# A change to a kernel

A Trainium2 kernel in Tile. Each change is traced through the code before it is run; then its result is given, and at the end why.

## The inputs

From the reference program:

~~~python
D_MODEL = 1024
BATCH = 1
SEQ = 512
DEPTH = 1
DEC_BATCH = 8
DEC_SEQ = 4
PAST_LEN = 4096
PAGE_SIZE = 128
LRU_WIDTH = D_MODEL // 2
LRU_HEADS = 8
LRU_HEAD_DIM = LRU_WIDTH // LRU_HEADS
LRU_CONV = 4
LRU_C = 8.0
SC_WIDTH = D_MODEL // 2
SC_CONV = 3
SSM_WIDTH = D_MODEL // 2
SSM_GROUP = 16
SSM_GROUPS = SSM_WIDTH // SSM_GROUP
SSM_STATE = 64
N_BRANCH = 3
D_FF = 4 * D_MODEL
N_IN = 2 * LRU_WIDTH + 3 * SC_WIDTH + SSM_WIDTH + N_BRANCH * D_MODEL
SPLITS = [LRU_WIDTH, 2 * LRU_WIDTH, 2 * LRU_WIDTH + SC_WIDTH, 2 * LRU_WIDTH + 2 * SC_WIDTH,
          2 * LRU_WIDTH + 3 * SC_WIDTH, 2 * LRU_WIDTH + 3 * SC_WIDTH + SSM_WIDTH]
ALPHA = (2 * DEPTH) ** 0.25
BETA = (8 * DEPTH) ** -0.25
LN_EPS = 1e-5
kernel_name = "hybrid_rglru_shortconv_s5_step"
F32 = jnp.float32
_first_inputs = setup_inputs
_narrow_inputs = setup_inputs
~~~

The reference program's inputs, by name, type and shape:

~~~text
x_prompt: float32 [1, 512, 1024]
x_sample: float32 [8, 4, 1024]
state_lru_conv: float32 [1, 8, 3, 512]
state_lru_h: float32 [1, 8, 512]
state_sconv: float32 [1, 8, 2, 512]
state_ssm_re: float32 [1, 8, 32, 64]
state_ssm_im: float32 [1, 8, 32, 64]
w_in: float32 [1, 1024, 6144]
conv_a_w: float32 [1, 4, 512]
conv_a_b: float32 [1, 512]
gate_x_w: float32 [1, 8, 64, 64]
gate_x_b: float32 [1, 512]
gate_a_w: float32 [1, 8, 64, 64]
gate_a_b: float32 [1, 512]
lru_lambda: float32 [1, 512]
conv_b_w: float32 [1, 3, 512]
ssm_a_re: float32 [1, 32, 64]
ssm_a_im: float32 [1, 32, 64]
ssm_log_dt: float32 [1, 32, 64]
ssm_b_re: float32 [1, 32, 64, 16]
ssm_b_im: float32 [1, 32, 64, 16]
ssm_c_re: float32 [1, 32, 16, 64]
ssm_c_im: float32 [1, 32, 16, 64]
ssm_d: float32 [1, 512]
glu_w: float32 [1, 512, 512]
glu_b: float32 [1, 512]
proj_a: float32 [1, 512, 1024]
proj_b: float32 [1, 512, 1024]
proj_c: float32 [1, 512, 1024]
w_out: float32 [1, 1024, 1024]
ln1_g: float32 [1, 1024]
ln1_b: float32 [1, 1024]
mlp_up: float32 [1, 1024, 4096]
mlp_down: float32 [1, 4096, 1024]
ln2_g: float32 [1, 1024]
ln2_b: float32 [1, 1024]
~~~

## The kernel

This version passes the check below. Parts that the changes do not touch are left out, as marked.

~~~python
import math
from contextlib import ExitStack
import numpy as np
import concourse.bass as bass
import concourse.tile as tile
from concourse import mybir
from concourse._compat import with_exitstack
from concourse.masks import make_identity
F32 = mybir.dt.float32
F32R = mybir.dt.float32r
I32 = mybir.dt.int32
AF = mybir.ActivationFunctionType
ALU = mybir.AluOpType
MUL, ADD, SUB = ALU.mult, ALU.add, ALU.subtract
D = 1024
NB, NS = 8, 4
TS = NB * NS
TP = 512
T = TS + TP
H2 = T // 2
HA = TS + TP // 2
HB = TP // 2
KT = D // 128
NCH = T // 4
ALPHA = 2.0 ** 0.25
EPS = 1e-5
MAGIC = 12582912.0
DFF = 4096
NG = DFF // 512
RAHEAD = 2
W2 = 1
AH1 = 4
CP = {}
# ... lines 34 to 39 left out
NCP = _o
ST = {"lc": 0, "lh": 108, "sc": 144, "sr": 216, "si": 360}
NST = 504
def z_blocks():
    us = [20, 21, 22, 23]
    xy = [b for c in range(4) for b in (c, 4 + c)]
    sb = [8, 9, 10, 11]
    cs = [b for c in range(4) for b in (12 + c, 16 + c)]
    return us, xy, sb, cs
@with_exitstack
def kernel_body(ctx: ExitStack, tc: tile.TileContext, I, O):
    nc = tc.nc
    V, S, G, PE = nc.vector, nc.scalar, nc.gpsimd, nc.tensor
    const = ctx.enter_context(tc.tile_pool(name="const", bufs=1))
    slot = ctx.enter_context(tc.tile_pool(name="slot", bufs=14))
    rawp = ctx.enter_context(tc.tile_pool(name="rawp", bufs=3))
    wp = ctx.enter_context(tc.tile_pool(name="wp", bufs=4))
    tp_ = ctx.enter_context(tc.tile_pool(name="tmp", bufs=4))
    small = ctx.enter_context(tc.tile_pool(name="small", bufs=6))
    psb = ctx.enter_context(tc.tile_pool(name="psb", bufs=4, space=bass.MemoryType.PSUM))
    ph1 = ExitStack()
    s1 = ph1.enter_context(tc.tile_pool(name="s1", bufs=1))
    s2 = ph1.enter_context(tc.tile_pool(name="s2", bufs=2))
    def stile(dt=F32, shape=(128, 4, T), name="s"):
        return slot.tile(list(shape), dt, tag="s", name=name)
    def ttile(n=T, name="t"):
        return tp_.tile([128, n], F32, tag="t", name=name)
    def big():
        return psb.tile([128, 2, 512], F32, tag="big", name="big")
    def flat(ps):
        return ps[:, :, 0:H2]
    def two(ap):
        return ap.rearrange("p (h n) -> p h n", h=2)
    NSUB = I["w"].shape[0]
    wst = {"raw": 0, "sub": 0, "r": {}, "hl": {}, "wp2": None, "cnt": -1, "ahead": 2}
    def w_load(i):
        r = rawp.tile([128, 1024], F32, tag="raw", name="raw")
        nc.sync.dma_start(out=r, in_=I["w"][i])
        wst["r"][i] = r
    def w_raw(i):
        while wst["raw"] <= min(i + RAHEAD, NSUB - 1):
            w_load(wst["raw"])
            wst["raw"] += 1
    def w_split(i):
        w_raw(i)
        r = wst["r"].pop(i)
        pool = wp
        if wst["wp2"] is not None:
            wst["cnt"] += 1
            if wst["cnt"] % (4 + W2) >= 4:
                pool = wst["wp2"]
        h = pool.tile([128, 1024], F32R, tag="wh", name="wh")
        l = pool.tile([128, 1024], F32R, tag="wl", name="wl")
        S.copy(h, r)
        V.tensor_tensor(l, r, h.bitcast(F32), op=SUB)
        wst["hl"][i] = (h, l)
    def wget(i, ahead=None):
        ahead = wst["ahead"] if ahead is None else ahead
        while wst["sub"] <= min(i + ahead, NSUB - 1):
            w_split(wst["sub"])
            wst["sub"] += 1
        return wst["hl"].pop(i)
    cur = [0]
    def wnext(ahead=None):
        r = wget(cur[0], ahead)
        cur[0] += 1
        return r
    def mm3(pairs, first, last, wh, wl, xh, xl):
        for oi, (w, x) in enumerate(((wh, xh), (wh, xl), (wl, xh))):
            for out, a, b in pairs:
                PE.matmul(out, w, x[:, a:b], start=first and oi == 0, stop=last and oi == 2)
    HALVES = ((0, H2), (H2, T))
    PHALVES = ((0, HA), (HA, T))
    def outs_flat(ps):
        return [(ps[:, h, 0:H2], h * H2, (h + 1) * H2) for h in range(2)]
    def outs_p(ps):
        return [(ps[:, 0, 0:HA], 0, HA), (ps[:, 1, TS:HA], HA, T)]
    warm = const.tile([128, 1], F32, name="warm")
    V.memset(warm, 0.0)
    S.activation(warm, warm, AF.Tanh)
    xr = [stile(name="xraw") for _ in range(2)]
    xh = [stile(F32R, name="xh") for _ in range(2)]
    xl = [stile(F32R, name="xl") for _ in range(2)]
    cp = const.tile([128, NCP], F32, name="cp")
    gw = const.tile([128, 2, 4, 128], F32, name="gw")
    def C(n, a=0, b=None):
        o, w = CP[n]
        return cp[:, o + a:o + (w if b is None else b)]
    st = const.tile([128, NST], F32, name="st")
    st_lc = st[:, 0:108].rearrange("p (c b k) -> p c b k", c=4, b=9)
# ... lines 130 to 133 left out
    UW = 384
    wu = {}
    for q in range(4):
        r = rawp.tile([128, 1024], F32, tag="raw", name="raw")
        if q == 0:
            for e in range(2):
                nc.sync.dma_start(out=xr[0][:, e], in_=I["xT"][:, e])
                nc.sync.dma_start(out=r[:, e * UW:(e + 1) * UW], in_=I["w"][q, :, e * UW:(e + 1) * UW])
        else:
            nc.sync.dma_start(out=xr[q // 2][:, 2 * (q % 2):2 * (q % 2) + 2], in_=I["xT"][:, 2 * q:2 * q + 2])
            nc.sync.dma_start(out=r[:, 0:2 * UW], in_=I["w"][q, :, 0:2 * UW])
        h = wp.tile([128, 1024], F32R, tag="wh", name="wh")
        l = wp.tile([128, 1024], F32R, tag="wl", name="wl")
        for e in range(2):
            k = 2 * q + e
            xv, xhv, xlv = (t[k // 4][:, k % 4] for t in (xr, xh, xl))
            ws = slice(e * UW, (e + 1) * UW)
            S.copy(xhv, xv)
            V.tensor_copy(h[:, ws], r[:, ws])
            V.tensor_tensor(l[:, ws], r[:, ws], h[:, ws].bitcast(F32), op=SUB)
            V.tensor_tensor(xlv, xv, xhv.bitcast(F32), op=SUB)
        wu[q] = (h, l)
    wst["raw"] = wst["sub"] = cur[0] = 4
    nc.sync.dma_start(out=cp, in_=I["cp"])
    nc.sync.dma_start(out=gw, in_=I["gw"])
    ident = const.tile([128, 128], F32, name="ident")
    make_identity(nc, ident)
    def X(k):
        return xh[k // 4][:, k % 4], xl[k // 4][:, k % 4]
    U = stile(shape=(128, 16, NCH), name="U")
    us_t = stile(shape=(128, 4, 4, NCH), name="us_t")
    def us_evac(ct, ps):
        for h in range(2):
            src = ps[:, h, 0:H2].rearrange("p (n s) -> p s n", s=4)
            dst = us_t[:, ct, :, h * (NCH // 2):(h + 1) * (NCH // 2)]
            (S.copy if h else V.tensor_copy)(dst, src)
    ups = [big() for _ in range(3)]
    for q in range(4):
        h, l = wu[q]
        for k2 in range(2):
            k = 2 * q + k2
            a, b = X(k)
            for ct in range(3):
                sl = slice(k2 * UW + ct * 128, k2 * UW + ct * 128 + 128)
                mm3(outs_flat(ups[ct]), k == 0, k == KT - 1, h[:, sl], l[:, sl], a, b)
    for ct in range(3):
        us_evac(ct, ups[ct])
    def tt(e, o, a, b, op):
        e.tensor_tensor(o, a, b, op=op)
    def ts(e, o, a, s0, s1_, op0, op1=None):
        if op1 is None:
            e.tensor_scalar(o, a, s0, None, op0=op0)
        else:
            e.tensor_scalar(o, a, s0, s1_, op0=op0, op1=op1)
    def ptile(n, name, dt=F32):
        return const.tile([128, n], dt, name=name)
    scr = {"o": 0}
    def stemp(n):
        o = scr["o"]
        scr["o"] += n
        return scr["t"][:, o:o + n]
    def precise_exp(dst, v, n, name):
        k = stemp(n)
        r = stemp(n)
        ii = ptile(n, name + "i", I32)
        ts(V, r, v, -87.0, 88.0, ALU.max, ALU.min)
        ts(V, k, r, 1.4426950408889634, MAGIC, MUL, ADD)
        ts(V, k, k, MAGIC, None, SUB)
        V.scalar_tensor_tensor(r, k, -0.693359375, r, op0=MUL, op1=ADD)
        V.scalar_tensor_tensor(r, k, 2.12194440e-4, r, op0=MUL, op1=ADD)
        cs = [1.0 / math.factorial(i) for i in range(8)]
        ts(V, dst, r, cs[7], cs[6], MUL, ADD)
        for c in cs[5::-1]:
            tt(V, dst, dst, r, MUL)
            ts(V, dst, dst, c, None, ADD)
        ts(V, ii, k, 127.0, 8388608.0, ADD, MUL)
        tt(V, dst, dst, ii.bitcast(F32), MUL)
    P = {}
    def params():
        scr["t"] = stile(shape=(128, 2176), name="scr")
        ev = stemp(20)
        ex = stemp(20)
        V.tensor_copy(ev[:, 0:16], C("ldt"))
        V.scalar_tensor_tensor(ev[:, 16:20], C("lam"), -1.0, C("lam"), op0=MUL, op1=ALU.min)
        precise_exp(ex, ev, 20, "e0")
        step, e = ex[:, 0:16], ex[:, 16:20]
# ... lines 220 to 232 left out
        V.scalar_tensor_tensor(sp, sp, 2.0, sq, op0=MUL, op1=ADD)
# ... lines 234 to 251 left out
        ts(V, kk, angf, 2.0 / math.pi, MAGIC, MUL, ADD)
        ts(V, kk, kk, MAGIC, None, SUB)
        c1 = float(np.float32(int(math.pi / 2 * 2048) / 2048.0))
        c2_ = math.pi / 2 - c1
# ... lines 256 to 261 left out
        sn = const.tile([128, 8, 16], F32, name="sn")
        cn = const.tile([128, 8, 16], F32, name="cn")
# ... lines 264 to 292 left out
        A_r = const.tile([128, 16, 4], F32, name="A_r")
        A_i = const.tile([128, 16, 4], F32, name="A_i")
        F_r = const.tile([128, 16, 4], F32, name="F_r")
        F_i = const.tile([128, 16, 4], F32, name="F_i")
        u1, u2 = stemp(16), stemp(16)
        def cmul(orr, oi, ar, ai, br, bi):
            tt(V, u1, ar, br, MUL)
            tt(V, u2, ai, bi, MUL)
            tt(V, orr, u1, u2, SUB)
            tt(V, u1, ar, bi, MUL)
            tt(V, u2, ai, br, MUL)
            tt(V, oi, u1, u2, ADD)
# ... lines 305 to 351 left out
    Y = stile(shape=(128, 16, NCH), name="Y")
    zc = stile(shape=(128, 4, 4, NCH), name="zc")
    SU = {}
    ssr = const.tile([128, 16, NB], F32, name="ssr")
    ssi = const.tile([128, 16, NB], F32, name="ssi")
    def ssm_pre(u):
        j0 = 2 * u
        bc = s1.tile([128, 2, 4, 32], F32, tag="bc", name="bc", bufs=2)
        nc.sync.dma_start(out=bc, in_=I["bc"][:, j0:j0 + 2])
        wt = s1.tile([128, 2, 2, 4, 32], F32, tag="wt", name="wt")
        oo = s2.tile([128, 2, 2, 4, 32], F32, tag="oo", name="oo")
        t1 = s1.tile([128, 2, 4, 32], F32, tag="xc", name="sp1")
        t2 = s1.tile([128, 2, 4, 32], F32, tag="xd", name="sp2")
        nci = s2.tile([128, 2, 32], F32, tag="nci", name="nci")
        sh = [128, 2, 4, 32]
        def cb(x):
            return x[:, j0:j0 + 2].unsqueeze(3).to_broadcast(sh)
        def bb(i):
            return bc[:, :, i].unsqueeze(2).to_broadcast(sh)
# ... lines 371 to 386 left out
    def ssm_a(u):
        q = SU[u]
        wt, bc, nci = q["wt"], q["bc"], q["nci"]
        pb = big()
# ... lines 391 to 395 left out
        W = s1.tile([128, 2, 2, 128], F32, tag="W", name="W")
# ... lines 397 to 401 left out
        M = s1.tile([128, 2, 128], F32, tag="M", name="M")
# ... lines 403 to 414 left out
    def ssm_b(u):
        q = SU[u]
        W = q["W"]
        j0 = 2 * u
        sps = []
        pb = big()
# ... lines 421 to 427 left out
        sr, si = sps[0][:, :, NB:], sps[1][:, :, NB:]
        er, ei = P["E_r"][:, j0:j0 + 2], P["E_i"][:, j0:j0 + 2]
        X_ = s1.tile([128, 2, 2, 128], F32, tag="X", name="X")
        a = s1.tile([128, 2, 128], F32, tag="xa", name="xa")
        b = s1.tile([128, 2, 128], F32, tag="xb", name="xb")
        c = s1.tile([128, 2, 128], F32, tag="xc", name="xc")
        d = s1.tile([128, 2, 128], F32, tag="xd", name="xd")
# ... lines 435 to 444 left out
        HP = s2.tile([128, 2, 2, 137], F32, tag="HP", name="HP")
# ... lines 446 to 457 left out
    def ssm_c(u):
        q = SU.pop(u)
        M, oo, HP = q["M"], q["oo"], q["HP"]
        b = big()
        y = b[:, 0, 0:2 * NCH].rearrange("p (j n) -> p j n", j=2)
        for j in range(2):
            PE.matmul(y[:, j], M[:, j], U[:, 2 * u + j], start=True, stop=False)
            PE.matmul(y[:, j], oo[:, 0, j].rearrange("p s c -> p (s c)"), HP[:, 0, j, 0:NCH], start=False, stop=False)
            PE.matmul(y[:, j], oo[:, 1, j].rearrange("p s c -> p (s c)"), HP[:, 1, j, 0:NCH], start=False, stop=True)
        S.activation(Y[:, 2 * u:2 * u + 2], y, AF.Gelu_apprx_tanh)
    def z_move(jj):
        for s in range(4):
            nc.sync.dma_start(out=zc[32 * jj:32 * jj + 32, :, s], in_=Y[32 * s:32 * s + 32, jj:16:4])
    def ssm_state():
# ... lines 472 to 475 left out
        a = s1.tile([128, 16, NB], F32, tag="xa", name="fa")
        b = s1.tile([128, 16, NB], F32, tag="xb", name="fb")
# ... lines 478 to 485 left out
    def z_tile(outs):
        h, l = wnext()
        for k in range(KT):
            a, b = X(k)
            sl = slice(k * 128, k * 128 + 128)
            mm3(outs, k == 0, k == KT - 1, h[:, sl], l[:, sl], a, b)
    ps = big()
# ... lines 493 to 495 left out
    def u_move(jj):
        for sx in range(4):
            nc.sync.dma_start(out=U[32 * sx:32 * sx + 32, jj:16:4], in_=us_t[32 * jj:32 * jj + 32, :, sx])
    SL, SH_, SSC = C("slc"), C("slh"), C("ssc")
# ... lines 500 to 503 left out
    def a_conv(ct, ps):
# ... lines 505 to 512 left out
        def w(k):
            return C("caw", 4 * k + ct, 4 * k + ct + 1)
        acc = ttile(568, "cacc")
        V.tensor_scalar(acc, xp[:, 0:568], w(0), C("cab", ct, ct + 1), op0=MUL, op1=ADD)
        for k in (1, 2):
            V.scalar_tensor_tensor(acc, xp[:, k:568 + k], w(k), acc, op0=MUL, op1=ADD)
        xc = ttile(T, "xc")
        V.scalar_tensor_tensor(xc[:, 0:TS].rearrange("p (b s) -> p b s", b=NB), xs[:, :, 3:7], w(3),
                               acc[:, 0:56].rearrange("p (b k) -> p b k", b=NB)[:, :, 0:4], op0=MUL, op1=ADD)
        V.scalar_tensor_tensor(xc[:, TS:T], xp[:, 59:571], w(3), acc[:, 56:568], op0=MUL, op1=ADD)
        xcs[ct] = xc
    def a_gate(ct):
        xc = xcs.pop(ct)
        hb, c2 = P["hb"], P["c2"]
        tx = ttile(T, "tx")
        for g in range(2):
            ps = big()
            for o, a, b in outs_flat(ps):
                PE.matmul(o, gw[:, g, ct], xc[:, a:b], start=True, stop=True)
            if g == 0:
                S.activation(two(tx), flat(ps), AF.Tanh, bias=hb[:, ct:ct + 1], scale=0.5)
                V.scalar_tensor_tensor(bx[:, ct], tx, 1.0, xc, op0=ADD, op1=MUL)
            else:
                ta = ttile(T, "ta")
                S.activation(two(ta), flat(ps), AF.Tanh, bias=hb[:, 4 + ct:5 + ct], scale=0.5)
                S.activation(aT[:, ct], ta, AF.Tanh, bias=c2[:, ct:ct + 1], scale=c2[:, ct:ct + 1])
    AQ = {}
    def a_sqrt():
        AQ["q"] = stile(name="q")
        S.activation(AQ["q"], aT, AF.Sqrt, scale=-1.0)
    def a_coef(ct):
        r = ttile(T, "r")
        ts(G, r, aT[:, ct], -1.0, 1.0, MUL, ADD)
        V.reciprocal(r, r)
        ts(G, aT[:, ct], r, 2.0, -1.0, MUL, ADD)
        tt(V, r, r, AQ["q"][:, ct], MUL)
        tt(V, bx[:, ct], bx[:, ct], r, MUL)
    def a_scan():
        tm = s1.tile([128, 4, NB], F32, tag="tm", name="tm")
        prev = C("slh").rearrange("p (c b) -> p c b", c=4)
        for s in range(4):
            tt(V, tm, aT[:, :, s:TS:4], prev, MUL)
            prev = bx[:, :, s:TS:4]
            tt(V, prev, tm, prev, ADD)
        S.copy(st_lh[:, :, 0:NB], prev)
        for ct in range(4):
            V.tensor_tensor_scan(bx[:, ct, TS:T], aT[:, ct, TS:T], bx[:, ct, TS:T], 0.0, op0=MUL, op1=ADD)
        S.copy(st_lh[:, :, NB:NB + 1], bx[:, :, T - 1:T])
        AQ["ah"], AQ["al"] = stile(F32R, name="ah"), stile(F32R, name="al")
    def a_out(ct):
        ah, al = AQ["ah"], AQ["al"]
        tt(V, gy[:, ct], gy[:, ct], bx[:, ct], MUL)
        S.copy(ah[:, ct], gy[:, ct])
        tt(V, al[:, ct], gy[:, ct], ah[:, ct].bitcast(F32), SUB)
    side = {}
    def at(i, f, *a):
        side.setdefault(i, []).append((f, a))
    def run_side(i):
        for f, a in side.pop(i, []):
            f(*a)
    U0 = 13
# ... lines 574 to 590 left out
    for ct in range(4):
        ps = big()
        z_tile(outs_p(ps))
        a_conv(ct, ps)
        run_side(ti)
        ti += 1
        ps = big()
        z_tile(outs_flat(ps))
        S.activation(two(gy[:, ct]), flat(ps), AF.Gelu_apprx_tanh)
        run_side(ti)
        ti += 1
    sbt = stile(name="sbt")
    for ct in range(4):
        ps = big()
        z_tile(outs_flat(ps))
        S.copy(two(sbt[:, ct]), flat(ps))
        run_side(ti)
        ti += 1
    bh, bl = stile(F32R, name="bh"), stile(F32R, name="bl")
    for ct in range(4):
        ps = big()
        z_tile(outs_p(ps))
        sc = ttile(T, "sc")
        S.copy(sc[:, 0:TS], ps[:, 0, 0:TS])
        S.copy(two(sc[:, TS:T]), ps[:, :, TS:HA])
        run_side(ti)
        ti += 1
        ps = big()
        z_tile(outs_p(ps))
        up = ttile(562, "up")
        us_ = up[:, 0:48].rearrange("p (b k) -> p b k", b=NB)
        V.tensor_copy(us_[:, :, 0:2], SSC[:, 16 * ct:16 * ct + 16].rearrange("p (b k) -> p b k", b=NB))
        V.memset(up[:, 48:50], 0.0)
        tt(V, us_[:, :, 2:6], ps[:, 0, 0:TS].rearrange("p (b s) -> p b s", b=NB),
           sc[:, 0:TS].rearrange("p (b s) -> p b s", b=NB), MUL)
        tt(V, two(up[:, 50:562]), ps[:, :, TS:HA], two(sc[:, TS:T]), MUL)
        S.copy(st_sc[:, ct, 0:NB], us_[:, :, 4:6])
        S.copy(st_sc[:, ct, NB], up[:, 560:562])
        def w(k):
            return C("cbw", 4 * k + ct, 4 * k + ct + 1)
        acc = ttile(560, "bacc")
        V.tensor_scalar(acc, up[:, 0:560], w(0), None, op0=MUL)
        V.scalar_tensor_tensor(acc, up[:, 1:561], w(1), acc, op0=MUL, op1=ADD)
        vv = ttile(T, "vv")
        V.scalar_tensor_tensor(vv[:, 0:TS].rearrange("p (b s) -> p b s", b=NB), us_[:, :, 2:6], w(2),
                               acc[:, 0:48].rearrange("p (b k) -> p b k", b=NB)[:, :, 0:4], op0=MUL, op1=ADD)
        V.scalar_tensor_tensor(vv[:, TS:T], up[:, 50:562], w(2), acc[:, 48:560], op0=MUL, op1=ADD)
        tt(V, vv, vv, sbt[:, ct], MUL)
        S.copy(bh[:, ct], vv)
        tt(V, bl[:, ct], vv, bh[:, ct].bitcast(F32), SUB)
        run_side(ti)
        ti += 1
    m = [stile(name="m") for _ in range(2)]
    def k4(ps_outs, W, c, kh, kl):
        h, l = W
        for k in range(4):
            sl = slice(k * 256 + c * 128, k * 256 + c * 128 + 128)
            mm3(ps_outs, k == 0, k == 3, h[:, sl], l[:, sl], kh[:, k], kl[:, k])
    def merge(kh, kl, first, out=None):
        nonlocal ti
        W = None
        for mt in range(8):
            g = big()
            z_tile(outs_flat(g))
            if mt % 2 == 0:
                W = wnext()
            p = big()
            k4(outs_flat(p), W, mt % 2, kh, kl)
            th = ttile(T, "th")
            S.activation(two(th), flat(g), AF.Tanh, scale=0.5)
            dst = m[mt // 4][:, mt % 4]
            if first:
                V.scalar_tensor_tensor(two(dst), two(th), 1.0, flat(p), op0=ADD, op1=MUL)
            else:
                V.scalar_tensor_tensor(two(th), two(th), 1.0, flat(p), op0=ADD, op1=MUL)
                tt(G if out is None else V, dst, dst, th, ADD)
            if out is not None:
                hd, ld = (t[mt // 4][:, mt % 4] for t in out)
                S.mul(hd, dst, 0.5)
                V.scalar_tensor_tensor(ld, dst, 0.5, hd.bitcast(F32), op0=MUL, op1=SUB)
            run_side(ti)
            ti += 1
    merge(bh, bl, True)
    merge(AQ["ah"], AQ["al"], False)
    for i in sorted(side):
        run_side(i)
    ph1.close()
    wst["wp2"] = ctx.enter_context(tc.tile_pool(name="wp2", bufs=W2))
    wst["ahead"] = 2 + W2
    zf = zc.rearrange("p c s n -> p c (s n)")
    zh, zl = stile(F32R, name="zh"), stile(F32R, name="zl")
    for ct in range(4):
        S.copy(zh[:, ct], zf[:, ct])
        tt(V, zl[:, ct], zf[:, ct], zh[:, ct].bitcast(F32), SUB)
    ch, cl = stile(F32R, name="ch"), stile(F32R, name="cl")
    W = None
    for ct in range(4):
        if ct % 2 == 0:
            W = wnext()
        ps = big()
        k4(outs_flat(ps), W, ct % 2, zh, zl)
        th = ttile(T, "th")
        S.activation(two(th), flat(ps), AF.Tanh, bias=P["hb"][:, 8 + ct:9 + ct], scale=0.5)
        V.scalar_tensor_tensor(th, th, 1.0, zf[:, ct], op0=ADD, op1=MUL)
        tv = th.rearrange("p (s n) -> p n s", s=4)
        cv, dv = (t[:, ct].rearrange("p (n s) -> p n s", s=4) for t in (ch, cl))
        S.mul(cv, tv, 0.5)
        V.scalar_tensor_tensor(dv, tv, 0.5, cv.bitcast(F32), op0=MUL, op1=SUB)
    mh = [stile(F32R, name="mh") for _ in range(2)]
    ml = [stile(F32R, name="ml") for _ in range(2)]
    merge(ch, cl, False, (mh, ml))
    nc.sync.dma_start(out=O["st"], in_=st)
    x1 = [stile(name="x1") for _ in range(2)]
    for a in range(2):
        nc.sync.dma_start(out=x1[a][:, :, 0:HA], in_=I["xT"][:, 4 * a:4 * a + 4, 0:HA])
    xtok = stile(shape=(128, 2, 1024), name="xtok")
    nc.sync.dma_start(out=xtok, in_=I["xB"].rearrange("(t p) d -> p t d", t=2))
    x1h = [stile(F32R, name="x1h") for _ in range(2)]
    x1l = [stile(F32R, name="x1l") for _ in range(2)]
    def pair_ap(t, mp, a, b):
        return t[mp // 2][:, 2 * (mp % 2):2 * (mp % 2) + 2, a:b]
    TOK = ((0, 32), (32, 160), (160, 288), (288, 416), (416, 544))
    L = {}
    epst = const.tile([128, 1], F32, name="epst")
    V.memset(epst, EPS)
    l1g = const.tile([128, 8], F32, name="l1g")
    ts(V, l1g, C("l1g"), -0.5, None, MUL)
    def ln_T(t):
        c0, c1 = TOK[t]
        n = c1 - c0
        tp = big()
        for ft in range(8):
            o = 128 * (ft % 4)
            PE.transpose(tp[0:n, ft // 4, o:o + 128], x1[ft // 4][:, ft % 4, c0:c1], ident)
        bs = small.tile([128, 2, 6], F32, tag="bs", name="bs")
        for h in range(2):
            V.bn_stats(bs[0:n, h], tp[0:n, h])
        L[t] = [n, tp, bs]
    def ln_rstd(n, bs):
        mv = small.tile([128, 2], F32, tag="mv", name="mv")
        V.bn_aggr(mv[0:n], bs[0:n])
        rs = small.tile([128, 4], F32, tag="rs", name="rs")
        v, y, q, nm = (rs[0:n, i:i + 1] for i in range(4))
        mu = mv[0:n, 0:1]
        S.activation(y, mv[0:n, 1:2], AF.Sqrt, bias=epst[0:n])
        ts(V, v, mv[0:n, 1:2], EPS, None, ADD)
        V.reciprocal(y, y)
        V.scalar_tensor_tensor(q, y, v, y, op0=MUL, op1=MUL)
        V.scalar_tensor_tensor(y, q, 3.0, y, op0=SUB, op1=MUL)
        return mu, y, nm
    def ln1_N(t):
        n, tp, bs = L[t]
        mu, y, nm = ln_rstd(n, bs)
        V.scalar_tensor_tensor(nm, mu, -1.0, y, op0=MUL, op1=MUL)
        xn = stile(shape=(128, 2, 512), name="xn")
        S.activation(xn[0:n], tp[0:n], AF.Identity, bias=nm, scale=y)
        L[t] = [n, xn]
    def ln1_B(t):
        n, xn = L.pop(t)
        c0, c1 = TOK[t]
        tq = big()
        for ft in range(8):
            o = 128 * (ft % 4)
            PE.transpose(tq[:, ft // 4, o:o + n], xn[0:n, ft // 4, o:o + 128], ident[0:n, 0:n])
        for ft in range(8):
            o = 128 * (ft % 4)
            dst, src = x1[ft // 4][:, ft % 4, c0:c1], tq[:, ft // 4, o:o + n]
            if ft % 2:
                S.activation(dst, src, AF.Identity, bias=C("l1b", ft, ft + 1), scale=l1g[:, ft:ft + 1])
            else:
                V.tensor_scalar(dst, src, l1g[:, ft:ft + 1], C("l1b", ft, ft + 1), op0=MUL, op1=ADD)
        for a in range(2):
            S.copy(x1h[a][:, :, c0:c1], x1[a][:, :, c0:c1])
            tt(G, x1l[a][:, :, c0:c1], x1[a][:, :, c0:c1], x1h[a][:, :, c0:c1].bitcast(F32), SUB)
    def kmm(outs, W, nk, kw, c, xs, k0, K):
        h, l = W
        for k in range(nk):
            sl = slice(k * kw + c, k * kw + c + 128)
            kk = k0 + k
            mm3(outs, kk == 0, kk == K - 1, h[:, sl], l[:, sl], xs[0][kk // 4][:, kk % 4], xs[1][kk // 4][:, kk % 4])
    def tokmm(out, W, xs, k0, K, c0, first):
        h, l = W
        for k in range(2):
            kk = k0 + k
            xa, xb = (x[kk // 4][:, kk % 4, c0:c0 + 128] for x in xs)
            sl = slice(512 * k, 512 * k + 512)
            for oi, (x, w) in enumerate(((xa, h), (xa, l), (xb, h))):
                PE.matmul(out, x, w[:, sl], start=first and kk == 0 and oi == 0, stop=kk == K - 1 and oi == 2)
    def wo_A():
        for mp in range(4):
            ps = big()
            for e in range(2):
                kmm([(ps[:, e, 0:HA], 0, HA)], wnext(), KT, 128, 0, (mh, ml), 0, KT)
            r = pair_ap(x1, mp, 0, HA)
            V.scalar_tensor_tensor(r, r, ALPHA, ps[:, :, 0:HA], op0=MUL, op1=ADD)
    bsB = [small.tile([128, 2, 6], F32, tag="bs", name="bs") for _ in range(2)]
    wob = {}
    def wo_B(i):
        c, q = divmod(i, 4)
        if q == 0:
            wob[c] = big()
        W = wnext()
        for t in range(2):
            tokmm(wob[c][:, t], W, (mh, ml), 2 * q, KT, HA + 128 * t, True)
        if q == 3:
            for t in range(2):
                r = xtok[:, t, 512 * c:512 * c + 512]
                V.scalar_tensor_tensor(r, r, ALPHA, wob[c][:, t], op0=MUL, op1=ADD)
                V.bn_stats(bsB[t][:, c], r)
            if c == 1:
                for t in range(2):
                    L[3 + t] = [128, xtok[:, t].rearrange("p (h n) -> p h n", h=2), bsB[t]]
    wo_A()
    wst["ahead"] = AH1
    sides = {0: [(ln_T, 0), (ln1_N, 0), (ln_T, 1), (ln1_N, 1)], 1: [(ln_T, 2), (ln1_N, 2)], 2: [(ln1_B, 0)],
             3: [(ln1_B, 1)], 4: [(ln1_B, 2)]}
    for i in range(8):
        wo_B(i)
        for f, a in sides.get(i, []):
            f(a)
    gb = stile(shape=(128, 2, 1024), name="gb")
    nc.sync.dma_start(out=gb, in_=I["ln2"].partition_broadcast(128))
    ts(G, gb[:, 0], gb[:, 0], -0.5, None, MUL)
    fs = {}
    def up_tile(g, f, lo, hi):
        if g not in fs:
            fs[g] = ([stile(F32R, name="fh")], [stile(F32R, name="fl")])
        fh, fl = fs[g][0][0], fs[g][1][0]
        ps = big()
        t = ttile(T, "rl")
        tv = t[:, 0:hi - lo]
        if hi - lo == T:
            kmm(outs_flat(ps), wnext(), KT, 128, 0, (x1h, x1l), 0, KT)
            S.activation(two(tv), flat(ps), AF.Relu)
        else:
            kmm([(ps[:, 0, 0:hi - lo], lo, hi)], wnext(), KT, 128, 0, (x1h, x1l), 0, KT)
            S.activation(tv, ps[:, 0, 0:hi - lo], AF.Relu)
        tt(V, tv, tv, tv, MUL)
        S.copy(fh[:, f, lo:hi], tv)
        tt(V, fl[:, f, lo:hi], tv, fh[:, f, lo:hi].bitcast(F32), SUB)
    def down(g):
        for mp in range(4):
            W = wnext()
            for e in range(2):
                ps = big()
                kmm(outs_flat(ps), W, 4, 256, 128 * e, fs[g], 0, 4)
                dst = two(x1[mp // 2][:, 2 * (mp % 2) + e])
                V.scalar_tensor_tensor(dst, dst, ALPHA if g == 0 else 1.0, flat(ps), op0=MUL, op1=ADD)
        fs.pop(g)
    sides = {0: [(ln1_N, 3), (ln1_N, 4)], 3: [(ln1_B, 3)], 4: [(ln1_B, 4)]}
    for i in range(8):
        up_tile(i // 4, i % 4, 0, HA)
        for f, a in sides.get(i, []):
            f(a)
    wst["ahead"] = 2 + W2
    for i in range(8):
        up_tile(i // 4, i % 4, HA, T)
    for g in range(2, NG):
        down(g - 2)
        for f in range(4):
            up_tile(g, f, 0, T)
    def downh(Ws, g, a, b, ln=()):
        n = b - a
        for mp in range(4):
            ps = big()
            for e in range(2):
                kmm([(ps[:, e, 0:n], a, b)], Ws[mp], 4, 256, 128 * e, fs[g], 0, 4)
            r = pair_ap(x1, mp, a, b)
            V.tensor_tensor(r, r, ps[:, :, 0:n], op=ADD)
            if mp < len(ln):
                ln_T(ln[mp])
                ln2_N(ln[mp])
    def ln2_N(t):
        n, *tp, bs = L.pop(t)
        if len(tp) == 1:
            tp = (tp[0][0:n, 0], tp[0][0:n, 1]) if t == 0 else tp[0]
        c0, c1 = TOK[t]
        mu, y, nm = ln_rstd(n, bs)
        if t in (1, 2):
            V.scalar_tensor_tensor(nm, mu, -1.0, y, op0=MUL, op1=MUL)
        yo = stile(shape=(128, 2, 512), name="yo")
        if t in (1, 2):
            S.activation(yo[0:n], tp[0:n], AF.Identity, bias=nm, scale=y)
            tt(G, yo[0:n], yo[0:n], gb[0:n, 0].rearrange("p (h n) -> p h n", h=2), MUL)
            tt(G, yo[0:n], yo[0:n], gb[0:n, 1].rearrange("p (h n) -> p h n", h=2), ADD)
            nc.gpsimd.dma_start(out=O["y"][c0:c1], in_=yo[0:n].rearrange("p h n -> p (h n)"))
        else:
            for h in range(2):
                v = yo[0:n, h]
                V.scalar_tensor_tensor(v, tp[h], mu, gb[0:n, 0, 512 * h:512 * h + 512], op0=SUB, op1=MUL)
                V.scalar_tensor_tensor(v, v, y, gb[0:n, 1, 512 * h:512 * h + 512], op0=MUL, op1=ADD)
                nc.sync.dma_start(out=O["y"][c0:c1, 512 * h:512 * h + 512], in_=v)
    def wslot():
        i = cur[0]
        cur[0] += 1
        assert wst["sub"] == i
        w_raw(i)
        wst["sub"] += 1
        r = wst["r"].pop(i)
        t = stile(F32R, shape=(128, 2, 1024), name="w7")
        S.copy(t[:, 0], r)
        V.tensor_tensor(t[:, 1], r, t[:, 0].bitcast(F32), op=SUB)
        return t[:, 0], t[:, 1]
    def toklast(out, c, c0):
        for e in range(2):
            h, l = W7[2 * c + e]
            for k in range(4):
                xa, xb = (x[0][:, k, c0:c0 + 128] for x in fs[g7])
                sl = slice(256 * k, 256 * k + 256)
                for oi, (x, w) in enumerate(((xa, h), (xa, l), (xb, h))):
                    PE.matmul(out[:, 256 * e:256 * e + 256], x, w[:, sl], start=False, stop=e == 1 and k == 3 and oi == 2)
    g6, g7 = NG - 2, NG - 1
    W6 = [wnext(0) for _ in range(4)]
    downh(W6, g6, 0, HA)
    W7 = [wslot() for _ in range(4)]
    downh(W7, g7, 0, HA)
    downh(W6, g6, HA, T, (1, 2, 0))
    for t in (3, 4):
        c0, c1 = TOK[t]
        ps = [big() for _ in range(2)]
        bs = small.tile([128, 2, 6], F32, tag="bs", name="bs")
        for c in range(2):
            for ft in range(4):
                PE.matmul(ps[c][:, 0, 128 * ft:128 * ft + 128], x1[c][:, ft, c0:c1], ident, start=ft == 0, stop=False)
            toklast(ps[c][:, 0], c, c0)
            V.bn_stats(bs[:, c], ps[c][:, 0])
        L[t] = [128, ps[0][:, 0], ps[1][:, 0], bs]
        ln2_N(t)
def _layout(i):
    f = np.float32
    def A(n):
        return np.asarray(i[n], dtype=f)
    x = np.concatenate([A("x_sample").reshape(TS, D), A("x_prompt").reshape(TP, D)], axis=0)
    xT = x.T.reshape(KT, 128, T).transpose(1, 0, 2)
    w_in = A("w_in")[0]
    def k8(w, cols):
        return w[:, cols].reshape(8, 128, -1).transpose(1, 0, 2).reshape(128, -1)
    def blk(w, b):
        return k8(w, slice(128 * b, 128 * b + 128))
    def k4(w, c):
        return w[:, 256 * c:256 * c + 256].reshape(4, 128, 256).transpose(1, 0, 2).reshape(128, 1024)
    us, xy, sb, cs = z_blocks()
    subs = []
    u3 = w_in[:, 128 * us[0]:128 * us[0] + 384].reshape(4, 2, 128, 384).transpose(0, 2, 1, 3).reshape(4, 128, 768)
    for q in range(4):
        subs.append(np.concatenate([u3[q], np.zeros((128, 256), f)], axis=1))
    subs.append(blk(w_in, us[3]))
    for b in xy + sb + cs:
        subs.append(blk(w_in, b))
    pj = {"a": A("proj_a")[0], "b": A("proj_b")[0], "c": A("proj_c")[0]}
    def merge(base, p):
        for mt in range(8):
            subs.append(blk(w_in, base + mt))
            if mt % 2 == 0:
                subs.append(k4(p, mt // 2))
    merge(32, pj["b"])
    merge(24, pj["a"])
    glu = A("glu_w")[0]
    for c in range(2):
        subs.append(k4(glu, c))
    merge(40, pj["c"])
    wo = A("w_out")[0]
    for b in range(8):
        subs.append(blk(wo, b))
    for c in range(2):
        for q in range(4):
            t = wo[256 * q:256 * q + 256, 512 * c:512 * c + 512]
            subs.append(t.reshape(2, 128, 512).transpose(1, 0, 2).reshape(128, 1024))
    mu, md = A("mlp_up")[0], A("mlp_down")[0]
    def ups(g):
        for b in range(4):
            subs.append(blk(mu, 4 * g + b))
    def downs(g):
        for c in range(4):
            subs.append(k4(md[512 * g:512 * g + 512], c))
    for _ in range(2):
        ups(0)
        ups(1)
    for g in range(2, NG):
        downs(g - 2)
        ups(g)
    downs(NG - 2)
    downs(NG - 1)
    w = np.stack(subs)
    def fm(v):
        return v.reshape(-1, 128).T
    def gp(v):
        return v.reshape(16, 128).T
    cols = {
        "caw": np.concatenate([fm(A("conv_a_w")[0, k]) for k in range(4)], axis=1),
        "cab": fm(A("conv_a_b")[0]), "gxb": fm(A("gate_x_b")[0]), "gab": fm(A("gate_a_b")[0]),
        "lam": fm(A("lru_lambda")[0]),
        "cbw": np.concatenate([fm(A("conv_b_w")[0, k]) for k in range(3)], axis=1),
        "glb": fm(A("glu_b")[0]), "l1g": fm(A("ln1_g")[0]), "l1b": fm(A("ln1_b")[0]),
        "slc": A("state_lru_conv")[0].reshape(NB, 3, 4, 128).transpose(3, 2, 0, 1).reshape(128, 96),
        "slh": A("state_lru_h")[0].reshape(NB, 4, 128).transpose(2, 1, 0).reshape(128, 32),
        "ssc": A("state_sconv")[0].reshape(NB, 2, 4, 128).transpose(3, 2, 0, 1).reshape(128, 64),
        "are": gp(A("ssm_a_re")[0]), "aim": gp(A("ssm_a_im")[0]), "ldt": gp(A("ssm_log_dt")[0]),
        "d": np.tile(A("ssm_d")[0].reshape(16, 32).T, (4, 1)),
        "h0r": A("state_ssm_re")[0].reshape(NB, 16, 128).transpose(2, 1, 0).reshape(128, 128),
        "h0i": A("state_ssm_im")[0].reshape(NB, 16, 128).transpose(2, 1, 0).reshape(128, 128),
    }
    cp = np.concatenate([cols[n] for n in CP], axis=1)
    gw = np.zeros((2, 4, 2, 64, 2, 64), f)
    for g, n in enumerate(("gate_x_w", "gate_a_w")):
        a = A(n)[0].reshape(4, 2, 64, 64)
        for e in range(2):
            gw[g, :, e, :, e, :] = a[:, e]
    gw = gw.reshape(2, 4, 128, 128).transpose(2, 0, 1, 3)
    bc = np.zeros((2, 64, 16, 4, 2, 16), f)
    for q, (n, tr) in enumerate((("ssm_b_re", 0), ("ssm_b_im", 0), ("ssm_c_re", 1), ("ssm_c_im", 1))):
        a = A(n)[0]
        if tr:
# ... lines 1004 to 1007 left out
    bc = bc.reshape(128, 16, 4, 32)
    ln2 = np.stack([A("ln2_g")[0], A("ln2_b")[0]])
    d = {"xT": xT, "xB": x[HA:], "w": w, "cp": cp, "gw": gw, "bc": bc, "ln2": ln2}
    return {k: np.ascontiguousarray(v) for k, v in d.items()}
def _unlayout(y, st):
    lc = st[:, 0:108].reshape(128, 4, 9, 3).transpose(2, 3, 1, 0).reshape(9, 3, 512)
    lh = st[:, 108:144].reshape(128, 4, 9).transpose(2, 1, 0).reshape(9, 512)
    sc = st[:, 144:216].reshape(128, 4, 9, 2).transpose(2, 3, 1, 0).reshape(9, 2, 512)
    sr = st[:, 216:360].reshape(128, 16, 9).transpose(2, 1, 0).reshape(9, 32, 64)
    si = st[:, 360:504].reshape(128, 16, 9).transpose(2, 1, 0).reshape(9, 32, 64)
    ys, yp = y[:TS].reshape(NB, NS, D), y[TS:].reshape(1, TP, D)
    states = (lc, lh, sc, sr, si)
    return (yp, ys) + tuple(np.ascontiguousarray(s[8:9][None]) for s in states) + \
        tuple(np.ascontiguousarray(s[0:8][None]) for s in states)
def kernel(**inputs):
    import concourse.bacc as _bacc
    from concourse.bass_utils import run_bass_kernel_spmd as _run
    nc = _bacc.Bacc("TRN2", target_bir_lowering=False, num_devices=1)
    lay = _layout(inputs)
    arrays = {f"in_{k}_dram": v for k, v in lay.items()}
    I = {k: nc.dram_tensor(f"in_{k}_dram", v.shape, F32, kind="ExternalInput").ap() for k, v in lay.items()}
    O = {
        "y": nc.dram_tensor("out_0_dram", (T, D), F32, kind="ExternalOutput").ap(),
        "st": nc.dram_tensor("out_1_dram", (128, NST), F32, kind="ExternalOutput").ap(),
# ... lines 1032 to 1034 left out
    r = _run(nc, [arrays], core_ids=[0])
    return _unlayout(np.asarray(r.results[0]["out_0_dram"]), np.asarray(r.results[0]["out_1_dram"]))
~~~

## The check

Each version is built for the chip and then run in the instruction-level simulator with its race detector on. The run must end, and the outputs must be finite and agree with the reference within bounds. A version can fail by a data race, a semaphore race, a deadlock, NaN or inf, wrong values, a read of memory that it has not written, or a refusal by the build. The simulator fills memory that was never written with NaN and refuses most reads of bytes that still belong to an earlier tile. Tile gives a tile its slot at its first write; tiles of one tag take their slots in the order in which the code first writes them, while other ready work may be reordered; a deadlock over slots is found when the kernel is built. The race detector takes semaphore waits and drains, with what follows from them, as order. Queue order serves between TensorE's matmuls and transposes, except in the row-tile case below; on another engine it does not order a compute instruction's write after an earlier compute instruction's read, whatever the distance. It also counts as data races, when nothing orders them, two engines on one PSUM bank and 32-partition quadrant, reads included; two matmuls from different row tiles of one tiling mode into one bank and quadrant; and two Pool instructions in which different Q7 cores both read or both write the same 16 partitions, the cores being counted from each operand's start partition. A wait on an engine's compute instruction covers its earlier compute instructions. Most reads of SBUF or PSUM bytes last written under another tensor's name are refused, padding included.

## Change 1, to the kernel above

~~~diff
--- before.py
+++ after.py
@@ -71,7 +71,7 @@
     def two(ap):
         return ap.rearrange("p (h n) -> p h n", h=2)
     NSUB = I["w"].shape[0]
-    wst = {"raw": 0, "sub": 0, "r": {}, "hl": {}, "wp2": None, "cnt": -1, "ahead": 2}
+    wst = {"raw": 0, "sub": 0, "r": {}, "hl": {}, "wp2": None, "cnt": -1, "ahead": 2, "lim": NSUB}
     def w_load(i):
         r = rawp.tile([128, 1024], F32, tag="raw", name="raw")
         nc.sync.dma_start(out=r, in_=I["w"][i])
@@ -83,6 +83,11 @@
     def w_split(i):
         w_raw(i)
         r = wst["r"].pop(i)
+        h, l = wtile()
+        S.copy(h, r)
+        V.tensor_tensor(l, r, h.bitcast(F32), op=SUB)
+        wst["hl"][i] = (h, l)
+    def wtile():
         pool = wp
         if wst["wp2"] is not None:
             wst["cnt"] += 1
@@ -90,12 +95,10 @@
                 pool = wst["wp2"]
         h = pool.tile([128, 1024], F32R, tag="wh", name="wh")
         l = pool.tile([128, 1024], F32R, tag="wl", name="wl")
-        S.copy(h, r)
-        V.tensor_tensor(l, r, h.bitcast(F32), op=SUB)
-        wst["hl"][i] = (h, l)
+        return h, l
     def wget(i, ahead=None):
         ahead = wst["ahead"] if ahead is None else ahead
-        while wst["sub"] <= min(i + ahead, NSUB - 1):
+        while wst["sub"] <= min(i + ahead, wst["lim"] - 1):
             w_split(wst["sub"])
             wst["sub"] += 1
         return wst["hl"].pop(i)
@@ -675,6 +678,8 @@
     for i in sorted(side):
         run_side(i)
     ph1.close()
+    srp = ctx.enter_context(tc.tile_pool(name="srp", bufs=1))
+    upp = ctx.enter_context(tc.tile_pool(name="upp", bufs=1))
     wst["wp2"] = ctx.enter_context(tc.tile_pool(name="wp2", bufs=W2))
     wst["ahead"] = 2 + W2
     zf = zc.rearrange("p c s n -> p c (s n)")
@@ -808,9 +813,6 @@
         wo_B(i)
         for f, a in sides.get(i, []):
             f(a)
-    gb = stile(shape=(128, 2, 1024), name="gb")
-    nc.sync.dma_start(out=gb, in_=I["ln2"].partition_broadcast(128))
-    ts(G, gb[:, 0], gb[:, 0], -0.5, None, MUL)
     fs = {}
     def up_tile(g, f, lo, hi):
         if g not in fs:
@@ -828,27 +830,145 @@
         tt(V, tv, tv, tv, MUL)
         S.copy(fh[:, f, lo:hi], tv)
         tt(V, fl[:, f, lo:hi], tv, fh[:, f, lo:hi].bitcast(F32), SUB)
-    def down(g):
-        for mp in range(4):
-            W = wnext()
-            for e in range(2):
-                ps = big()
-                kmm(outs_flat(ps), W, 4, 256, 128 * e, fs[g], 0, 4)
-                dst = two(x1[mp // 2][:, 2 * (mp % 2) + e])
-                V.scalar_tensor_tensor(dst, dst, ALPHA if g == 0 else 1.0, flat(ps), op0=MUL, op1=ADD)
-        fs.pop(g)
     sides = {0: [(ln1_N, 3), (ln1_N, 4)], 3: [(ln1_B, 3)], 4: [(ln1_B, 4)]}
     for i in range(8):
         up_tile(i // 4, i % 4, 0, HA)
         for f, a in sides.get(i, []):
             f(a)
-    wst["ahead"] = 2 + W2
+    wst["lim"] = cur[0] + 8
     for i in range(8):
         up_tile(i // 4, i % 4, HA, T)
+    X1 = [[t[i] for t in (x1h, x1l)] for i in range(2)]
+    N1, N2 = slice(0, H2), slice(H2, T)
+    Tt = [stile(F32R, shape=(128, 2, 4, H2), name="Tt") for _ in range(4)]
+    def t_make():
+        sr = srp.tile([128, 2, 4, H2], F32, tag="sr", name="sr")
+        u, v = sr[:, 0], sr[:, 1]
+        def put(i, t):
+            S.copy(Tt[i][:, 0], t)
+            V.tensor_tensor(Tt[i][:, 1], t, Tt[i][:, 0].bitcast(F32), op=SUB)
+        tt(V, u, x1[0][:, :, N2], x1[0][:, :, N1], SUB)
+        put(0, u)
+        tt(V, v, x1[1][:, :, N2], u, SUB)
+        put(1, v)
+        tt(V, u, x1[1][:, :, N2], x1[0][:, :, N2], SUB)
+        put(2, u)
+        tt(V, v, x1[1][:, :, N1], v, SUB)
+        put(3, v)
+    def B(i, n):
+        return [x[:, :, n] for x in X1[i]]
+    def Tx(i):
+        return [Tt[i][:, 0], Tt[i][:, 1]]
+    wq = {"prep": [], "n": 0, "live": 0, "t": []}
+    def pump():
+        while wq["live"] < 4 + W2 and wq["n"] < len(wq["prep"]):
+            wq["t"].append(wq["prep"][wq["n"]]())
+            wq["n"] += 1
+            wq["live"] += 1
+    def take():
+        pump()
+        return wq["t"].pop(0)
+    def done():
+        wq["live"] -= 1
+        pump()
+    def raw(i, j):
+        w_raw(j)
+        return wst["r"][i]
+    def split(src, n=1024):
+        h, l = wtile()
+        S.copy(h[:, 0:n], src)
+        V.tensor_tensor(l[:, 0:n], src, h[:, 0:n].bitcast(F32), op=SUB)
+        return h, l
+    def add_plain(i):
+        wq["prep"].append(lambda: split(raw(i, i)))
+    def add_pair(i):
+        sd = {}
+        def p_s():
+            a, b = raw(i, i), raw(i + 1, i)
+            sr = srp.tile([128, 2048], F32, tag="sr", name="sr")
+            A11, A12, A21, A22 = a[:, 0:512], a[:, 512:], b[:, 0:512], b[:, 512:]
+            S1, S2, S3, S4 = (sr[:, 512 * q:512 * q + 512] for q in range(4))
+            tt(G, S1, A21, A22, ADD)
+            tt(G, S2, S1, A11, SUB)
+            tt(G, S3, A11, A21, SUB)
+            tt(G, S4, A12, S2, SUB)
+            sd["s"] = sr
+            return split(sr[:, 0:1024])
+        wq["prep"] += [lambda: split(raw(i, i)), p_s, lambda: split(sd["s"][:, 1024:]),
+                       lambda: split(raw(i + 1, i)[:, 512:], 512)]
+    def prod(out, W, o, x):
+        h, l = W
+        for k in range(4):
+            sl = slice(o + 128 * k, o + 128 * k + 128)
+            for oi, (w, y) in enumerate(((h, x[0]), (h, x[1]), (l, x[0]))):
+                PE.matmul(out, w[:, sl], y[:, k], start=k == 0 and oi == 0, stop=k == 3 and oi == 2)
+    def up_pair(g, q):
+        if g not in fs:
+            fs[g] = ([stile(F32R, name="fh")], [stile(F32R, name="fl")])
+        fh, fl = fs[g][0][0], fs[g][1][0]
+        t = [ttile(T, "rl") for _ in range(2)]
+        uu = upp.tile([128, 4, H2], F32, tag="uu", name="uu")
+        p1, u2, u3, u4 = (uu[:, i] for i in range(4))
+        def mk():
+            return big()[:, 0, 0:H2]
+        P1 = mk()
+        Wa = take()
+        prod(P1, Wa, 0, B(0, N1))
+        S.copy(p1, P1)
+        Ws = take()
+        P5 = mk()
+        prod(P5, Ws, 0, Tx(0))
+        P6 = mk()
+        prod(P6, Ws, 512, Tx(1))
+        done()
+        tt(V, u2, P6, p1, ADD)
+        tt(V, u4, P5, u2, ADD)
+        Wt = take()
+        P7 = mk()
+        prod(P7, Wt, 0, Tx(2))
+        tt(V, u3, P7, u2, ADD)
+        tt(V, t[1][:, N2], P7, u4, ADD)
+        P4 = mk()
+        Wz = take()
+        prod(P4, Wz, 0, Tx(3))
+        done()
+        tt(V, t[1][:, N1], P4, u3, ADD)
+        P2 = mk()
+        prod(P2, Wa, 512, B(1, N1))
+        done()
+        tt(V, t[0][:, N1], P2, p1, ADD)
+        P3 = mk()
+        prod(P3, Wt, 512, B(1, N2))
+        done()
+        tt(V, t[0][:, N2], P3, u4, ADD)
+        for e in range(2):
+            f, v = 2 * q + e, t[e]
+            S.activation(v, v, AF.Relu)
+            S.activation(v, v, AF.Square)
+            S.copy(fh[:, f], v)
+            tt(V, fl[:, f], v, fh[:, f].bitcast(F32), SUB)
+    def down_mp(g, mp, W):
+        for e in range(2):
+            ps = big()
+            kmm(outs_flat(ps), W, 4, 256, 128 * e, fs[g], 0, 4)
+            dst = two(x1[mp // 2][:, 2 * (mp % 2) + e])
+            V.scalar_tensor_tensor(dst, dst, ALPHA if g == 0 else 1.0, flat(ps), op0=MUL, op1=ADD)
+    t_make()
+    base = cur[0]
     for g in range(2, NG):
-        down(g - 2)
-        for f in range(4):
-            up_tile(g, f, 0, T)
+        for q in range(2):
+            add_plain(base)
+            add_plain(base + 1)
+            add_pair(base + 2)
+            base += 4
+    for g in range(2, NG):
+        for q in range(2):
+            for mp in (2 * q, 2 * q + 1):
+                down_mp(g - 2, mp, take())
+                done()
+            up_pair(g, q)
+        fs.pop(g - 2)
+    cur[0] = base
     def downh(Ws, g, a, b, ln=()):
         n = b - a
         for mp in range(4):
@@ -899,6 +1019,11 @@
                 sl = slice(256 * k, 256 * k + 256)
                 for oi, (x, w) in enumerate(((xa, h), (xa, l), (xb, h))):
                     PE.matmul(out[:, 256 * e:256 * e + 256], x, w[:, sl], start=False, stop=e == 1 and k == 3 and oi == 2)
+    wst["sub"] = cur[0]
+    wst["lim"] = NSUB
+    gb = stile(shape=(128, 2, 1024), name="gb")
+    nc.sync.dma_start(out=gb, in_=I["ln2"].partition_broadcast(128))
+    ts(G, gb[:, 0], gb[:, 0], -0.5, None, MUL)
     g6, g7 = NG - 2, NG - 1
     W6 = [wnext(0) for _ in range(4)]
     downh(W6, g6, 0, HA)
@@ -967,8 +1092,11 @@
         ups(0)
         ups(1)
     for g in range(2, NG):
-        downs(g - 2)
-        ups(g)
+        for q in range(2):
+            for c in (2 * q, 2 * q + 1):
+                subs.append(k4(md[512 * (g - 2):512 * (g - 1)], c))
+            for b in (2 * q, 2 * q + 1):
+                subs.append(blk(mu, 4 * g + b))
     downs(NG - 2)
     downs(NG - 1)
     w = np.stack(subs)
~~~

### Trace

1. The hunks in order.
 a. `wst` gains `"lim": NSUB`.
 b. `w_split` hands tile creation to `wtile()`; tags `wh`/`wl` and the `cnt % (4 + W2)` rule are kept.
 c. `wget` is bounded by `lim`.
 d. Pools `srp` and `upp`, one buffer each, open after `ph1.close()`.
 e. `gb` moves from before the MLP to after its middle groups.
 f. `down` goes; `ahead` stays at `AH1`=4; `lim = cur[0] + 8`.
 g. `X1`, four `Tt` tiles of tag `s`, `t_make`, a weight queue `wq`, `add_pair`, `prod`, `up_pair` and `down_mp` arrive: a seven-product 2x2 scheme.
 h. `sub`, `lim` and `cur` are restored before `W6`.
 i. `_layout` interleaves two down blocks and two up blocks per half group.

2. Weight order. `_layout` appends, for each g and q, downs c=2q,2q+1 and then blocks 4g+2q, 4g+2q+1. The kernel queues `add_plain(base)`, `add_plain(base + 1)`, `add_pair(base + 2)`, then `base += 4`. Consumption is `down_mp` for mp=2q,2q+1, then `up_pair(g, q)`. Six groups give 48 tiles on both sides, and `cur[0] = base` lands on the first of `downs(NG - 2)`. This matches.

3. Algebra. A `blk` tile holds eight 128-column K blocks, so a[:,0:512]=A11, a[:,512:]=A12, b gives A21 and A22. `p_s` makes S1=A21+A22, S2=S1-A11, S3=A11-A21, S4=A12-S2. `t_make` makes T1=B12-B11, T2=B22-T1, T3=B22-B12, and finally B21-T2. Products: P1=A11·B11, P5=S1·T1, P6=S2·T2, P7=S3·T3, P4=A22·(B21-T2), P2=A12·B21, P3=S4·B22. Then u2=P6+P1, u4=P5+u2, u3=P7+u2. The outputs are C11=P2+P1, C12=P3+u4, C21=P4+u3, C22=P7+u4. With T4 negated, C21=u3+P4 is the right sign. All four match the Winograd identity, and t[e] maps to f=2q+e.

4. Is x1 read after a down update? `t_make()` is traced before the first `down_mp`, so the later x1 writes wait on its reads. `X1` uses `x1h`/`x1l`, which `ln1_B` fills for all 544 columns and nothing overwrites. This closes at `t_make()`.

5. SBUF space. Per partition `sr` is max(2·4·272, 2048)·4 = 8704 B, `uu` is 4·272·4 = 4352 B, `wp2` is 8192 B: 21248 B. The closed `s1` held bc 2048, wt 2048, xc 1024, xd 1024, W 2048, M 1024, X 2048, xa 1024, xb 1024, tm 128: 13440 B. `s2` held oo 4096, nci 512, HP 4384: 8992 B. That is 22432 B from printed lines alone, at least 1184 B more than the new pools take. `Tt` is 2·4·272·4 = 8704 B, the size that tag `s` already has. Space closes.

6. Slots of tag `s`, 14 in all. After the second `up_tile` loop: x1 2, x1h 2, x1l 2, fs[0] 2, fs[1] 2, `Tt` 4 = 14. `mh`, `ml`, `xtok` and the xn tiles have had their last readers by then, and `gb` is no longer held. Then `up_pair(2, 0)` first writes `fh` of fs[2] at `S.copy(fh[:, f], v)`, while fs[0] is still to be read by `down_mp(0, 2)` and `down_mp(0, 3)`, which come later in the code. Is that a cycle? Those two need their weights, PSUM slots and x1. Their weights need the four weights of `up_pair(2, 0)` consumed; those matmuls and the PSUM reads end in `uu` and `t`, and do not need `fh`. `down_mp` takes no `t` tile. No other `s` tile is first written between. So the down work can be placed ahead of the waiting copy, fs[0] is released, and fs[2] gets its slots. The same holds for fs[3] against fs[1], a middle trip fs[5] against fs[3], and the last, fs[7] against fs[5]. There is no dependency cycle, but the schedule relies on reordering.

7. Tag `t`, four slots: `up_pair(2, 0)` holds two while its `fh` waits, and `down_mp` needs none, so fs[0] still drains. `up_pair(2, 1)` has two more. `uu`, one slot, has its last read in the P3 sum, before `fh`. Closed.

8. Weight slots. `pump` keeps at most five live. First pump: d0, d1, Wa, Ws, Wt; done(d0) prepares Wz and done(d1) prepares the next d0. The release order Ws, Wz, Wa, Wt is not the order of creation, while `wp2` serves every fifth tile. Can that jam? Five before Wz is d0, before Wt the previous Wz, before Ws the previous Wt, before Wa the previous Ws, all consumed earlier. Five before the next d1 is Wa, whose last product P2 needs nothing newer than Wz. In `wp`, Wz meets at most Wa, Ws and Wt. No cycle.

9. Raw slots, three. On entry `w_raw(base-1)` has loaded up to base+1. Item Wa calls `w_raw(base+2)`, loading up to base+4; base+2, base+3 and base+4 then fill the slots. Wz reads base+3, and only the next d0 calls `w_raw(base+4)`, loading base+5 and base+6. Every replaced tile has its last reader traced before. `sr` is written by the next `p_s` after the Wt split has read it. The last `w_raw(end-2)` leaves tile `end` loaded, where `W6` starts; `wst["sub"] = cur[0]` makes `wslot`'s assert true.

10. The `lim` bound: the first loop with ahead 4 splits up to cur+3, below cur+8. The second loop stops at lim, so no tile is split twice, and `hl` is empty at `take()`.

11. PSUM. Each product fills 272 fp32 = 1088 B of bank 0 of its own `big` tile, with start on its first matmul only. Four tiles cover P1, P5, P6, P7; P4 waits for P1's copy. Every VectorE sum of a product has one PSUM input (`P6, p1`; `P5, u2`; `P7, u2`; `P7, u4`; `P4, u3`; `P2, p1`; `P3, u4`), so the Trainium skill's limit of one PSUM tensor input holds. The added GpSimd sums touch SBUF only.

12. Unwritten reads: Wz splits 512 columns, and `prod(P4, Wz, 0, ...)` reads 0:512. All four quarters of `uu` and both halves of `t[0]` and `t[1]` are written before they are read. `Tt` planes 0 and 1 are both written by `put` as F32R. Closed.

13. `gb` now asks for its slot after fs[7], when `Tt`, `x1h` and `x1l` end. x1 2, fs 4, gb 1 and four `w7` tiles make 11, leaving three for `yo`. Its GpSimd scaling precedes every reader.

14. Accuracy: the three-term high/low products remain; the sums of blocks add fp32 cancellation of a few roundings. The bounds are not printed, so a little risk stays.

15. Weighing: no certain fault was found. The riskiest new access is the first write of fs[2] with all 14 slots held; it closes because `down_mp(g - 2, mp, take())` for mp 2 and 3 depends on nothing that waits for `fh`. A deadlock at build is the main residual fear, then accuracy. The forecast is a pass.

Verdict before the run: it passes the check (chance of passing: 77 in 100).

### Result

The version passed the check.

## Why change 1 passed

A near version deadlocked:

~~~text
DeadlockException: Deadlock detected!
Tile Tt_6145 (needed by I-6157, InstTensorCopy from kernel.py::851) is waiting for a slot of tag 's' of pool 'slot' (bufs=14); all of that tag's slots are held by Tt_6142, Tt_6143, Tt_6144, fh_5522, fh_5711, fl_5523, fl_5712, gb_5519, x1_4963, x1_4964, x1h_4969, x1h_4970, x1l_4971, x1l_4972.
Tile sr_6183 (needed by I-6184, InstTensorTensor from kernel.py::185) is waiting for a slot of tag 'sr' (without tag= or offset=, a tile's tag is its name) of pool 'srp' (bufs=1); all of that tag's slots are held by sr_6146.
[cut]
~~~

From that version to this one (the hunks that bear on the fault; 3 others are left out):

~~~diff
--- before.py
+++ after.py
@@ -814,7 +814,4 @@
         for f, a in sides.get(i, []):
             f(a)
-    gb = stile(shape=(128, 2, 1024), name="gb")
-    nc.sync.dma_start(out=gb, in_=I["ln2"].partition_broadcast(128))
-    ts(G, gb[:, 0], gb[:, 0], -0.5, None, MUL)
     fs = {}
     def up_tile(g, f, lo, hi):
@@ -1020,4 +1022,7 @@
     wst["sub"] = cur[0]
     wst["lim"] = NSUB
+    gb = stile(shape=(128, 2, 1024), name="gb")
+    nc.sync.dma_start(out=gb, in_=I["ln2"].partition_broadcast(128))
+    ts(G, gb[:, 0], gb[:, 0], -0.5, None, MUL)
     g6, g7 = NG - 2, NG - 1
     W6 = [wnext(0) for _ in range(4)]
~~~

The tightest place is tag `s`, which has 14 slots. When `t_make` runs, x1, x1h, x1l, fs[0] and fs[1] hold ten, and the four `Tt` tiles make exactly 14. This fits because `gb = stile(shape=(128, 2, 1024), name="gb")` now stands after the last `up_pair`.

In the near version `gb` was written before the MLP and is still read in `ln2_N`. Its message lists `gb_5519`, three `Tt`, two `fh`, two `fl` and six x1-type tiles as the 14 holders, with `Tt_6145` left waiting. The second wait follows: `sr_6146` likely is the tile of `t_make`, whose last `put(3, v)` needs that slot. `p_s` then cannot get its `sr`, the sums for `Ws` are not made, and the later weights needed by `down_mp(0, 2)` and `down_mp(0, 3)` stay behind. Those calls would have released fs[0]. The rule, from the message and the check's text, is that a tile needs a free slot at its first write.

After `t_make`, `fh` of fs[2] also waits on full slots. Nothing that the remaining down calls need depends on that `fh`, so fs[0] drains. Whether the other edited hunks were also needed is not run; the message is cut.

On a chip. No chip run of this version is shown, and a pass in the simulator leaves that open.

The trace in hindsight. The forecast was right. Step 6 decided it: it counts 14 holders, notes that `gb` is gone, and shows that the wait of fs[2] has an exit; step 13 recounts 11 at the end. The result settles its doubts about reordering, and step 14's accuracy guess for the tested inputs.

Step 8 is false in "Wz meets at most Wa, Ws and Wt": `done()` after the first `down_mp` makes Wz while the second down weight, Wa, Ws and Wt are all live, so `wp` can also hold that down weight. It does not wait on Wz, so the conclusion stands. Its "all consumed earlier" is also false for the next Ws: the `done()` after P2 prepares that tile while Wt still has P3 to serve. P3 does not need the next Ws, so there is still no cycle. Step 6 overstates "Their weights need the four weights of `up_pair(2, 0)` consumed": the weight of `down_mp(0, 2)` is prepared at the `done()` of the second `down_mp`, and that of `down_mp(0, 3)` at the `done()` after P6, when only Ws of the four is used up. The weaker need leaves its conclusion standing.

No step rested on left-out lines for its verdict; step 5 used only printed tiles as a lower bound.

To carry over. When a change adds tiles to a shared tag, list every holder at the first write of the last new tile, including tiles loaded early and read late. Then check that whatever releases a slot does not depend on the waiting tile.
